# A change to a kernel

A Trainium2 kernel in Tile. Each change is traced through the code before it is run; then its result is given, and at the end why.

## The inputs

From the reference program:

~~~python
D_MODEL = 2048
BATCH = 1
SEQ = 256
DEPTH = 1
MEM_LEN = 256
EPS = 1e-6
SG_CHUNK = 128
SG_GROUPS = 8
SG_WIDTH = D_MODEL // 2
SG_GROUP_DIM = SG_WIDTH // SG_GROUPS
GLA_HEADS = 4
GLA_DK = D_MODEL // 2
GLA_DV = D_MODEL
GLA_HEAD_K = GLA_DK // GLA_HEADS
GLA_HEAD_V = GLA_DV // GLA_HEADS
GLA_GATE_RANK = 16
GLA_TAU = 16.0
GLA_CHUNK = 64
GLA_LOG_DECAY_MIN = -1.0
XA_HEADS = 4
XA_HEAD_DIM = 128
XA_WIDTH = XA_HEADS * XA_HEAD_DIM
D_FF = 5632
CONV_WIDTH = 3
IN_SPLITS = (2 * SG_WIDTH, GLA_DK, GLA_DK, GLA_DV, GLA_DV, GLA_GATE_RANK, D_MODEL, D_MODEL)
N_IN = 2 * SG_WIDTH + 2 * GLA_DK + 2 * GLA_DV + GLA_GATE_RANK + 2 * D_MODEL
kernel_name = 'hybrid_sgmlp_gla_xattn_convffn_block'
_drawn_inputs = setup_inputs
def setup_inputs(seed: int = 0) -> dict:
    key = jax.random.key(seed)
    ks = jax.random.split(key, 32)
    f32 = jnp.float32
    def nrm(k, shape, scale):
        return jax.random.normal(k, shape, f32) * scale
    def gain(k, shape):
        return 1.0 + 0.1 * jax.random.normal(k, shape, f32)
    L, D = DEPTH, D_MODEL
    return {
        'x': nrm(ks[0], (BATCH, SEQ, D), 1.0),
        'mem': nrm(ks[1], (BATCH, MEM_LEN, D), 1.0),
        'pre_norm_mix': gain(ks[2], (L, D)),
        'w_in': nrm(ks[3], (L, D, N_IN), D ** -0.5),
        'sg_ln_g': gain(ks[4], (L, SG_WIDTH)),
        'sg_ln_b': nrm(ks[5], (L, SG_WIDTH), 0.02),
        'sg_w': nrm(ks[6], (L, SG_GROUPS, SG_CHUNK, SG_CHUNK), SG_CHUNK ** -0.5),
        'sg_b': gain(ks[7], (L, SG_GROUPS, SG_CHUNK)),
        'gla_w_gate2': nrm(ks[8], (L, GLA_GATE_RANK, GLA_DK), GLA_GATE_RANK ** -0.5),
        'gla_b_gate': nrm(ks[9], (L, GLA_DK), 0.1),
        'gla_norm_g': gain(ks[10], (L, GLA_HEAD_V)),
        'w_proj_a': nrm(ks[11], (L, SG_WIDTH, D), SG_WIDTH ** -0.5),
        'w_proj_b': nrm(ks[12], (L, GLA_DV, D), GLA_DV ** -0.5),
        'w_out': nrm(ks[13], (L, D, D), D ** -0.5),
        'post_norm_mix': gain(ks[14], (L, D)),
        'pre_norm_xa': gain(ks[15], (L, D)),
        'mem_norm_g': gain(ks[16], (L, D)),
        'xa_wq': nrm(ks[17], (L, D, XA_WIDTH), D ** -0.5),
        'xa_wk': nrm(ks[18], (L, D, XA_WIDTH), D ** -0.5),
        'xa_wv': nrm(ks[19], (L, D, XA_WIDTH), D ** -0.5),
        'xa_wo': nrm(ks[20], (L, XA_WIDTH, D), XA_WIDTH ** -0.5),
        'post_norm_xa': gain(ks[21], (L, D)),
        'pre_norm_ffn': gain(ks[22], (L, D)),
        'ffn_w_up': nrm(ks[23], (L, D, 2 * D_FF), D ** -0.5),
        'ffn_conv_w': nrm(ks[24], (L, CONV_WIDTH, 2 * D_FF), CONV_WIDTH ** -0.5),
        'ffn_conv_b': nrm(ks[25], (L, 2 * D_FF), 0.02),
        'ffn_w_down': nrm(ks[26], (L, D_FF, D), D_FF ** -0.5),
        'post_norm_ffn': gain(ks[27], (L, D)),
    }
def setup_inputs(seed=0):
    import zlib
    import numpy as np
    out = dict(_drawn_inputs(seed))
    spreads = {}
    factors = {'sg_ln_b': 7.495, 'gla_b_gate': 2.765, 'ffn_conv_b': 4.082}
    for name, (base, spread) in spreads.items():
        noise = np.random.default_rng([zlib.crc32(name.encode()), seed]).standard_normal(out[name].shape)
        drawn = base * np.exp(spread * noise) if base else spread * noise
        out[name] = __import__('jax').numpy.asarray(drawn.astype(out[name].dtype))
    for name, factor in factors.items():
        out[name] = (out[name] * factor).astype(out[name].dtype)
    return out
~~~

## The kernel

This version passes the check below. Parts that the changes do not touch are left out, as marked.

~~~python
import math
from contextlib import ExitStack
import numpy as np
import concourse.bass as bass
import concourse.tile as tile
from concourse import mybir
from concourse._compat import with_exitstack
F32 = mybir.dt.float32
F32R = mybir.dt.float32r
AF = mybir.ActivationFunctionType
ALU = mybir.AluOpType
AX = mybir.AxisListType
P = 128
S = 256
NT = S // P
D = 2048
KD = D // P
SGW = 1024
SGG = 8
H = 4
DK = 1024
DV = 2048
HV = DV // H
XW = 512
FF = 5632
# ... lines 26 to 32 stand in the diff
C_SGB = C_CW + 3 * NJ
N_COLS = C_SGB + SGG
K_ID, K_M0, K_M1 = 0, P, 3 * P
N_CONST = 5 * P
@with_exitstack
def block_kernel(ctx: ExitStack, tc: tile.TileContext, a, out):
    nc = tc.nc
    def pool(stack, name, bufs=1, space=None, side=None):
        kw = {"space": space} if space is not None else {}
        if side is not None:
            kw["side"] = side
        return stack.enter_context(tc.tile_pool(name=name, bufs=bufs, **kw))
    const = pool(ctx, "const")
    wpool = pool(ctx, "wpool")
    psum = pool(ctx, "psum", 1, bass.MemoryType.PSUM)
    stat = pool(ctx, "stat", 4)
# ... lines 49 to 106 stand in the diff
            nc.vector.tensor_tensor(out=dst_lo, in0=src, in1=dst_hi.bitcast(F32), op=ALU.subtract)
        else:
# ... lines 109 to 131 stand in the diff
                           scale=cols[:, c0 + k:c0 + k + 1])
    def transp_split(src, t, dst, k0, name):
        tp = aux_psum(name)
        for i in range(4):
            nc.tensor.transpose(tp[:, i * P:(i + 1) * P], src[:, i * P:(i + 1) * P], ident)
        tv = tp.rearrange("p (k c) -> p k c", k=4)
        split_psum(dst[:, k0:k0 + 4, 0, t * P:(t + 1) * P], dst[:, k0:k0 + 4, 1, t * P:(t + 1) * P], tv)
    def load_tok(src, p, tag, name, bufs=2):
        ts = []
        for t in range(NT):
            x = p.tile([P, D], F32, tag=tag, bufs=bufs, name=f"{name}_{t}")
            nc.sync.dma_start(out=x, in_=src[t * P:(t + 1) * P, :])
            ts.append(x)
        return ts
    def bcast(p, src, n, tag, name):
# ... lines 147 to 234 stand in the diff
                        e = EK[:, f, :, :] if which == "k" else E1[:, f, 0:4:2, :]
                        nc.vector.tensor_tensor(
                            out=T[:, fi, 0:S].rearrange("p (a c) -> p a c", a=2),
                            in0=tq.rearrange("p (a c) -> p a c", a=2), in1=e, op=ALU.mult)
                        if which == "k":
                            nc.vector.tensor_tensor(out=T[:, fi, S:S + P], in0=tq[:, 0:P], in1=E1[:, f, 1, :], op=ALU.mult)
                        else:
                            nc.vector.tensor_tensor(out=T[:, fi, S:S + P], in0=tq[:, P:S], in1=E1[:, f, 3, :], op=ALU.mult)
                aps = aux_psum(f"att_{h}")
                for i, c in enumerate((0, P, S)):
# ... lines 245 to 326 stand in the diff
            sp = pool(st, "mg", side="right")
            for n in range(4):
                acc = [None] * NT
                for wm, wp, yT, K in ((a["w_ma"], a["w_pa"], yaT, SGW // P), (a["w_mb"], a["w_pb"], ybT, KD)):
                    ps = tok_block(wm, n, hT, KD, "m")
# ... lines 332 to 338 stand in the diff
                        pr = sp.tile([P, 512], F32, tag="pr", bufs=5, name=f"pr_{n}_{t}")
                        nc.vector.tensor_tensor(out=pr, in0=ps[t], in1=sgs[t], op=ALU.mult)
                        if acc[t] is None:
                            acc[t] = pr
                        else:
                            nc.vector.tensor_tensor(out=pr, in0=pr, in1=acc[t], op=ALU.add)
                            transp_split(pr, t, mT, 4 * n, f"mt_{n}_{t}")
    res = pool(ctx, "res", side="left")
    x3 = [res.tile([P, D], F32, name=f"x3_{t}") for t in range(NT)]
    with ExitStack() as xa:
        yp = pool(xa, "yp1", side="left")
        x2 = [yp.tile([P, D], F32, name=f"x2_{t}") for t in range(NT)]
        memT = yp.tile([P, KD, NT, S], F32R, name="memT")
# ... lines 352 to 361 stand in the diff
        kT = xp.tile([P, H, S], F32, name="kT")
        qT = xp.tile([P, H, S], F32, name="qT")
        vt = xp.tile([P, NT, XW], F32, name="vt")
        def head_feat(w, j, xT, dst, name):
            ps = feat_block(w, j, xT, name)
            tq = xp.tile([P, S], F32, tag="tq", bufs=2, name="tqx")
            nc.scalar.copy(out=tq, in_=ps[:, S:2 * S])
# ... lines 369 to 380 stand in the diff
                    h = 2 * h2 + i
                    nc.tensor.matmul(sps[:, i * S:(i + 1) * S], qT[:, h, t * P:(t + 1) * P], kT[:, h, :],
                                     start=True, stop=True)
# ... lines 384 to 394 stand in the diff
                for i in range(2):
                    nc.vector.tensor_scalar_mul(pn[:, i, :], pn[:, i, :], ri[:, i:i + 1])
                pns.append(pn)
        vps = tok_block(a["xa_wv"], 0, memT, KD, "xv")
        for t in range(NT):
            nc.scalar.copy(out=vt[:, t, :], in_=vps[t])
        oT = xp.tile([P, H, NT, S], F32R, name="oT")
        for h in range(H):
            tp = aux_psum(f"ptp_{h}")
            for m in range(NT):
                for t in range(NT):
                    nc.tensor.transpose(tp[:, (m * NT + t) * P:(m * NT + t + 1) * P],
                                        pns[t * 2 + h // 2][:, h % 2, m * P:(m + 1) * P], ident)
            pT = xp.tile([P, NT, S], F32, tag="pT", bufs=2, name=f"pT_{h}")
            nc.vector.tensor_copy(out=pT, in_=tp.rearrange("p (m s) -> p m s", m=2))
            ops = aux_psum(f"xo_{h}")
            for m in range(NT):
# ... lines 412 to 455 stand in the diff
    return np.ascontiguousarray(
        w.reshape(K // (ku * P), ku, P, N // 512, 512).transpose(3, 0, 2, 1, 4)
    ).reshape(N // 512, K // (ku * P), P, UW)
def _feat_layout(w):
    K, N = w.shape
    ku = UW // P
    return np.ascontiguousarray(
        w.reshape(K // (ku * P), ku, P, N // P, P).transpose(3, 0, 2, 1, 4)
    ).reshape(N // P, K // (ku * P), P, UW)
def _constants():
    i = np.arange(P)
    s, t = i[:, None], i[None, :]
    mid = (((t >= 64) & (s >= 64) & (s <= t)).astype(np.float32)
           - ((t < 64) & (s > t) & (s < 64)).astype(np.float32))
    after = (s > t).astype(np.float32)
    upto = (s <= t).astype(np.float32)
    return np.concatenate([np.eye(P, dtype=np.float32), mid, after, mid, upto], axis=1)
def kernel(**inputs):
# ... lines 474 to 477 left out
    o = np.cumsum([0, 2 * SGW, DK, DK, DV, DV, 16, D, D])
    part = {n: w_in[:, o[i]:o[i + 1]] for i, n in enumerate(("sg", "q", "k", "v", "og", "glr", "ma", "mb"))}
    gate2 = np.zeros((33, DK), np.float32)
    gate2[:16] = w["gla_w_gate2"][0]
    gate2[32] = w["gla_b_gate"][0]
    glr = np.zeros((D, P), np.float32)
    glr[:, :16] = part["glr"]
    def col(v):
        return v.reshape(-1, P).T
    cols = np.concatenate(
# ... lines 488 to 491 left out
        axis=1,
    )
    arrays = {
        "x": w["x"].reshape(S, D),
        "mem": w["mem"].reshape(S, D),
        "cols": cols,
        "kst": _constants(),
        "gate2": gate2,
        "sg_wT": w["sg_w"][0].transpose(2, 0, 1),
        "sg_ln_g": w["sg_ln_g"][0],
        "sg_ln_b": w["sg_ln_b"][0],
        "gla_norm_g": w["gla_norm_g"][0],
# ... lines 504 to 506 left out
        "w_glr": _feat_layout(glr),
        "w_q": _feat_layout(part["q"]),
        "w_k": _feat_layout(part["k"]),
        "xa_wq": _feat_layout(w["xa_wq"][0]),
        "xa_wk": _feat_layout(w["xa_wk"][0]),
        "w_up": _feat_layout(w["ffn_w_up"][0]),
        "w_v": _tok_layout(part["v"]),
        "w_og": _tok_layout(part["og"]),
        "w_sg": _tok_layout(part["sg"]),
        "w_ma": _tok_layout(part["ma"]),
        "w_mb": _tok_layout(part["mb"]),
        "w_pa": _tok_layout(w["w_proj_a"][0]),
        "w_pb": _tok_layout(w["w_proj_b"][0]),
        "w_o": _tok_layout(w["w_out"][0]),
        "xa_wv": _tok_layout(w["xa_wv"][0]),
        "xa_wo": _tok_layout(w["xa_wo"][0]),
        "w_dn": _tok_layout(w["ffn_w_down"][0]),
# ... lines 524 to 530 left out
    out = nc.dram_tensor("out_0", (S, D), F32, kind="ExternalOutput").ap()
# ... lines 532 to 535 left out
~~~

## The check

Each version is built for the chip and then run in the instruction-level simulator with its race detector on. The run must end, and the outputs must be finite and agree with the reference within bounds. A version can fail by a data race, a semaphore race, a deadlock, NaN or inf, wrong values, a read of memory that it has not written, or a refusal by the build. The simulator fills memory that was never written with NaN and refuses most reads of bytes that still belong to an earlier tile. Tile gives a tile its slot at its first write; tiles of one tag take their slots in the order in which the code first writes them, while other ready work may be reordered; a deadlock over slots is found when the kernel is built.

## Change 1, to the kernel above

~~~diff
--- before.py
+++ after.py
@@ -26,7 +26,8 @@
 KF = FF // P
 NJ = 2 * KF
 EPS = 1e-6
-UW = 1024
+UW = 2048
+HW = 1024
 C_MIX, C_XA, C_MEM, C_FFN = 0, KD, 2 * KD, 3 * KD
 C_CB = 4 * KD
 C_CW = C_CB + NJ
@@ -49,58 +50,95 @@
     cols = const.tile([P, N_COLS], F32, name="cols")
     kst = const.tile([P, N_CONST], F32, name="kst")
     neg_half = const.tile([P, 2], F32, name="neg_half")
+    ones = const.tile([P, P], F32, name="ones")
     nc.gpsimd.memset(neg_half, -0.5)
+    nc.gpsimd.memset(ones, 1.0)
     ident = kst[:, K_ID:K_ID + P]
     def mm_psum(name):
         return psum.tile([P, 512], F32, tag="mm", bufs=6, name=name)
     def aux_psum(name):
         return psum.tile([P, 512], F32, tag="aux", bufs=2, name=name)
-    def split_unit(src):
-        raw = wpool.tile([P, UW], F32, tag="raw", bufs=6, name="raw")
-        nc.sync.dma_start(out=raw, in_=src)
-        hi = wpool.tile([P, UW], F32R, tag="hi", bufs=3, name="hi")
-        lo = wpool.tile([P, UW], F32R, tag="lo", bufs=3, name="lo")
+    def split_half(raw):
+        hi = wpool.tile([P, HW], F32R, tag="hi", bufs=4, name="hi")
+        lo = wpool.tile([P, HW], F32R, tag="lo", bufs=4, name="lo")
         nc.scalar.copy(out=hi, in_=raw)
         nc.vector.tensor_tensor(out=lo, in0=raw, in1=hi.bitcast(F32), op=ALU.subtract)
         return hi, lo
-    def tok_block(w, n, xT, K, name):
+    def load_raw(src):
+        raw = wpool.tile([P, UW], F32, tag="raw", bufs=3, name="raw")
+        nc.sync.dma_start(out=raw, in_=src)
+        return [raw[:, i * HW:(i + 1) * HW] for i in range(UW // HW)]
+    def pieces(w, n, nu):
+        for u in range(nu):
+            for half in load_raw(w[n, u]):
+                yield split_half(half)
+    def tok_mm(ps, xT, k, t, wh, wl, first, last):
+        xh = xT[:, k, 0, t * P:(t + 1) * P]
+        xl = xT[:, k, 1, t * P:(t + 1) * P]
+        nc.tensor.matmul(ps, xh, wh, start=first, stop=False)
+        nc.tensor.matmul(ps, xl, wh, start=False, stop=False)
+        nc.tensor.matmul(ps, xh, wl, start=False, stop=last)
+    def tok_block(w, n, xT, K, name, srcs=None):
         ps = [mm_psum(f"{name}_{n}_{t}") for t in range(NT)]
-        ku = UW // 512
-        for u in range(K // ku):
-            hi, lo = split_unit(w[n, u])
-            for kk in range(ku):
-                k = u * ku + kk
-                wh = hi[:, kk * 512:(kk + 1) * 512]
-                wl = lo[:, kk * 512:(kk + 1) * 512]
-                for t in range(NT):
-                    xh = xT[:, k, 0, t * P:(t + 1) * P]
-                    xl = xT[:, k, 1, t * P:(t + 1) * P]
-                    nc.tensor.matmul(ps[t], xh, wh, start=k == 0, stop=False)
-                    nc.tensor.matmul(ps[t], xl, wh, start=False, stop=False)
-                    nc.tensor.matmul(ps[t], xh, wl, start=False, stop=k == K - 1)
+        kp = HW // 512
+        for i, (hi, lo) in enumerate(srcs if srcs is not None else pieces(w, n, K * 512 // UW)):
+            for kk in range(kp):
+                k = i * kp + kk
+                c = slice(kk * 512, (kk + 1) * 512)
+                for t in range(NT):
+                    tok_mm(ps[t], xT, k, t, hi[:, c], lo[:, c], k == 0, k == K - 1)
         return ps
+    def feat_piece(ps, xT, i, hi, lo):
+        kp = HW // P
+        for kk in range(kp):
+            k = i * kp + kk
+            c = slice(kk * P, (kk + 1) * P)
+            big = (ps, hi[:, c], xT[:, k, :, :])
+            small = (ps[:, S:2 * S], lo[:, c], xT[:, k, 0, :])
+            if k < KD - 1:
+                nc.tensor.matmul(*big, start=k == 0, stop=False)
+                nc.tensor.matmul(*small, start=False, stop=False)
+            else:
+                nc.tensor.matmul(*small, start=False, stop=False)
+                nc.tensor.matmul(*big, start=False, stop=True)
     def feat_block(w, j, xT, name):
         ps = mm_psum(f"{name}_{j}")
-        ku = UW // P
-        for u in range(KD // ku):
-            hi, lo = split_unit(w[j, u])
-            for kk in range(ku):
-                k = u * ku + kk
-                big = (ps, hi[:, kk * P:(kk + 1) * P], xT[:, k, :, :])
-                small = (ps[:, S:2 * S], lo[:, kk * P:(kk + 1) * P], xT[:, k, 0, :])
-                if k < KD - 1:
-                    nc.tensor.matmul(*big, start=k == 0, stop=False)
-                    nc.tensor.matmul(*small, start=False, stop=False)
-                else:
-                    nc.tensor.matmul(*small, start=False, stop=False)
-                    nc.tensor.matmul(*big, start=False, stop=True)
+        for i, (hi, lo) in enumerate(pieces(w, j, KD * P // UW)):
+            feat_piece(ps, xT, i, hi, lo)
         return ps
-    def rstd_of(ss, eps_scale, name):
+    def feat_pair(w, js, xT, name):
+        pss = [mm_psum(f"{name}_{j}") for j in js]
+        raws = [load_raw(w[j, 0]) for j in js]
+        for i in range(UW // HW):
+            for ps, raw in zip(pss, raws):
+                feat_piece(ps, xT, i, *split_half(raw[i]))
+        return pss
+    def rstd_of(ss, scale, name, out_=None):
         ms = stat.tile([P, 1], F32, tag="ms", name=f"ms_{name}")
-        nc.vector.tensor_scalar(out=ms, in0=ss, scalar1=eps_scale, scalar2=EPS, op0=ALU.mult, op1=ALU.add)
-        r = stat.tile([P, 1], F32, tag="rs", name=f"rs_{name}")
+        nc.vector.tensor_scalar(out=ms, in0=ss, scalar1=scale, scalar2=EPS, op0=ALU.mult, op1=ALU.add)
+        r = stat.tile([P, 1], F32, tag="rs", name=f"rs_{name}") if out_ is None else out_
         nc.gpsimd.tensor_tensor(out=r, in0=ms, in1=neg_half[:, 0:1], op=ALU.pow)
         return r
+    def row_rstd(xs, p, name):
+        rs = []
+        for t in range(NT):
+            ss4 = stat.tile([P, 4], F32, tag="ss4", name=f"ss4_{name}_{t}")
+            for n in range(4):
+                junk = p.tile([P, 512], F32, tag="junk", bufs=2, name=f"jk_{name}")
+                nc.scalar.activation(out=junk, in_=xs[t][:, n * 512:(n + 1) * 512], func=AF.Square,
+                                     accum_out=ss4[:, n:n + 1])
+            ss = stat.tile([P, 1], F32, tag="ss", name=f"ss_{name}_{t}")
+            nc.vector.reduce_sum(out=ss, in_=ss4, axis=AX.X)
+            r = const.tile([P, 1], F32, name=f"r_{name}_{t}")
+            rs.append(rstd_of(ss, 1.0 / D, f"{name}_{t}", r))
+        return rs
+    def row_bcast(rs, dst, name):
+        tp = aux_psum(f"rb_{name}")
+        for t in range(NT):
+            dg = stat.tile([P, P], F32, tag="dg", bufs=2, name=f"dg_{name}_{t}")
+            nc.vector.tensor_scalar_mul(dg, ident, rs[t])
+            nc.tensor.matmul(tp[:, t * P:(t + 1) * P], ones, dg, start=True, stop=True)
+        nc.scalar.copy(out=dst, in_=tp[:, 0:S])
     def split_psum(dst_hi, dst_lo, src, scale=None):
         if scale is None:
             nc.scalar.copy(out=dst_hi, in_=src)
@@ -109,23 +147,14 @@
             nc.scalar.activation(out=dst_hi, in_=src, func=AF.Copy, scale=scale)
             nc.vector.scalar_tensor_tensor(
                 out=dst_lo, in0=src, scalar=scale, in1=dst_hi.bitcast(F32), op0=ALU.mult, op1=ALU.subtract)
-    def norm_T(xs, c0, dst, name):
-        dgs = []
-        for t in range(NT):
-            ss = stat.tile([P, 1], F32, tag="ss", name=f"ss_{name}_{t}")
-            junk = dst[:, t * 4:(t + 1) * 4].rearrange("p a b c -> p (a b c)")
-            nc.scalar.activation(out=junk, in_=xs[t], func=AF.Square, accum_out=ss)
-            r = rstd_of(ss, 1.0 / D, f"{name}_{t}")
-            dg = stat.tile([P, P], F32, tag="dg", name=f"dg_{name}_{t}")
-            nc.vector.tensor_scalar_mul(dg, ident, r)
-            dgs.append(dg)
+    def gain_T(xs, c0, dst, name):
         for k2 in range(KD // 2):
-            tp = aux_psum(f"ntp_{name}_{k2}")
+            tp = mm_psum(f"ntp_{name}_{k2}")
             for kk in range(2):
                 for t in range(NT):
                     k = 2 * k2 + kk
-                    nc.tensor.matmul(tp[:, (kk * NT + t) * P:(kk * NT + t + 1) * P],
-                                     xs[t][:, k * P:(k + 1) * P], dgs[t], start=True, stop=True)
+                    nc.tensor.transpose(tp[:, (kk * NT + t) * P:(kk * NT + t + 1) * P],
+                                        xs[t][:, k * P:(k + 1) * P], ident)
             for kk in range(2):
                 k = 2 * k2 + kk
                 split_psum(dst[:, k, 0, :], dst[:, k, 1, :], tp[:, kk * S:(kk + 1) * S],
@@ -147,88 +176,204 @@
         b = p.tile([P, n], F32, tag=tag, name=name)
         nc.sync.dma_start(out=b, in_=src.partition_broadcast(P))
         return b
-    def post_norm(w, xT, K, xs, gbc, ygs, p, name):
+    def post_norm(w, xT, K, xs, gbc, ygs, p, name, groups, done=None):
         ss4 = [stat.tile([P, 4], F32, tag="ss4", name=f"ss4_{name}_{t}") for t in range(NT)]
-        for n in range(4):
-            ps = tok_block(w, n, xT, K, name)
-            for t in range(NT):
-                sl = slice(n * 512, (n + 1) * 512)
-                junk = p.tile([P, 512], F32, tag="junk", bufs=2, name=f"jk_{name}")
-                nc.scalar.activation(out=junk, in_=ps[t], func=AF.Square, accum_out=ss4[t][:, n:n + 1])
-                nc.vector.tensor_tensor(out=ygs[t][:, sl], in0=ps[t], in1=gbc[:, sl], op=ALU.mult)
-        outs = []
-        for t in range(NT):
+        def leave(ps, n, t):
+            sl = slice(n * 512, (n + 1) * 512)
+            junk = p.tile([P, 512], F32, tag="junk", bufs=2, name=f"jk_{name}")
+            nc.scalar.activation(out=junk, in_=ps, func=AF.Square, accum_out=ss4[t][:, n:n + 1])
+            nc.vector.tensor_tensor(out=ygs[t][:, sl], in0=ps, in1=gbc[:, sl], op=ALU.mult)
+        def finish(t):
             ss = stat.tile([P, 1], F32, tag="ss", name=f"ssy_{name}_{t}")
             nc.vector.reduce_sum(out=ss, in_=ss4[t], axis=AX.X)
             r = rstd_of(ss, 1.0 / D, f"y{name}_{t}")
-            nc.vector.scalar_tensor_tensor(
-                out=ygs[t], in0=ygs[t], scalar=r, in1=xs[t], op0=ALU.mult, op1=ALU.add)
-            outs.append(ygs[t])
-        return outs
+            for n in range(4):
+                sl = slice(n * 512, (n + 1) * 512)
+                nc.vector.scalar_tensor_tensor(
+                    out=ygs[t][:, sl], in0=ygs[t][:, sl], scalar=r, in1=xs[t][:, sl], op0=ALU.mult, op1=ALU.add)
+                if done is not None:
+                    done(t, sl)
+        for ns in groups:
+            last = 3 in ns
+            if len(ns) == 1:
+                ps = tok_block(w, ns[0], xT, K, name)
+                for t in range(NT):
+                    leave(ps[t], ns[0], t)
+                if last:
+                    for t in range(NT):
+                        finish(t)
+            else:
+                held = [list(pieces(w, n, K * 512 // UW)) for n in ns]
+                for t in range(NT):
+                    for n, hl in zip(ns, held):
+                        ps = mm_psum(f"{name}_{n}_{t}")
+                        for k in range(K):
+                            hi, lo = hl[k // 2]
+                            c = slice(k % 2 * 512, (k % 2 + 1) * 512)
+                            tok_mm(ps, xT, k, t, hi[:, c], lo[:, c], k == 0, k == K - 1)
+                        leave(ps, n, t)
+                    if last:
+                        finish(t)
     mt = ctx.enter_context(ExitStack())
     with ExitStack() as mix:
         mp = pool(mix, "mp", side="left")
         hT = mp.tile([P, KD, NT, S], F32R, name="hT")
+        yaT = mp.tile([P, SGW // P, NT, S], F32R, name="yaT")
+        gl = mix.enter_context(ExitStack())
+        ep = pool(gl, "gexp", side="right")
+        E1 = ep.tile([P, 8, 4, P], F32, name="E1")
+        EK = ep.tile([P, 8, 2, P], F32, name="EK")
+        rbc = ep.tile([P, S], F32, name="rbc")
+        glr = ep.tile([33, S], F32, name="glr")
+        gate2 = ep.tile([33, DK], F32, name="gate2")
+        kr = ep.tile([P, 4, P], F32R, name="kr")
         with ExitStack() as st:
-            sp = pool(st, "sp0", side="right")
-            xs = load_tok(a["x"], sp, "x0", "x0")
-            nc.sync.dma_start(out=cols, in_=a["cols"])
-            nc.sync.dma_start(out=kst, in_=a["kst"])
-            norm_T(xs, C_MIX, hT, "mix")
-        ybT = mp.tile([P, KD, NT, S], F32R, name="ybT")
-        with ExitStack() as st:
-            gp = pool(st, "gla", side="right")
-            qk = st.enter_context(ExitStack())
-            ep = pool(qk, "gexp", side="right")
-            gate2 = ep.tile([33, DK], F32, name="gate2")
+            sp = pool(st, "sg", side="right")
+            bst = [sp.tile([P, 2, 6], F32, tag="bst", bufs=2, name=f"bst_{t}") for t in range(NT)]
+            vv = [sp.tile([P, SGW], F32, tag="vv", bufs=2, name=f"vv_{t}") for t in range(NT)]
+            uu = [sp.tile([P, SGW], F32, tag="uu", bufs=2, name=f"uu_{t}") for t in range(NT)]
+            sgw = sp.tile([P, SGG, P], F32, name="sgw")
+            with ExitStack() as st2:
+                xp0 = pool(st2, "sp0", side="right")
+                xh = [[xp0.tile([P, HW], F32, name=f"x0_{t}_{i}") for i in range(2)] for t in range(NT)]
+                def load_x(i):
+                    for t in range(NT):
+                        nc.sync.dma_start(out=xh[t][i], in_=a["x"][t * P:(t + 1) * P, i * HW:(i + 1) * HW])
+                nc.sync.dma_start(out=kst, in_=a["kst"])
+                nc.sync.dma_start(out=cols, in_=a["cols"])
+                first = [wpool.tile([P, UW], F32, tag="raw", bufs=3, name="raw") for _ in range(2)]
+                def load_first(u, i):
+                    c = slice(i * HW, (i + 1) * HW)
+                    nc.sync.dma_start(out=first[u][:, c], in_=a["w_sg"][2, u, :, c])
+                load_first(0, 0)
+                load_x(0)
+                load_first(0, 1)
+                load_x(1)
+                load_first(1, 0)
+                load_first(1, 1)
+                def first_pieces():
+                    for r in first:
+                        for i in range(2):
+                            yield split_half(r[:, i * HW:(i + 1) * HW])
+                    for u in (2, 3):
+                        for half in load_raw(a["w_sg"][2, u]):
+                            yield split_half(half)
+                class XV:
+                    def __init__(self, t):
+                        self.t = t
+                    def __getitem__(self, ix):
+                        c = ix[1]
+                        i = c.start // HW
+                        return xh[self.t][i][ix[0], c.start - i * HW:c.stop - i * HW]
+                xv = [XV(t) for t in range(NT)]
+                gain_T(xv, C_MIX, hT, "mix")
+                ps = tok_block(a["w_sg"], 2, hT, KD, "sg", first_pieces())
+                rs = row_rstd(xv, xp0, "mix")
+                row_bcast(rs, rbc, "mix")
             nc.sync.dma_start(out=gate2, in_=a["gate2"])
-            gnbc = bcast(gp, a["gla_norm_g"], HV, "gnbc", "gnbc")
+            nc.sync.dma_start(out=sgw, in_=a["sg_wT"])
+            nc.gpsimd.affine_select(
+                out=sgw, in_=sgw, pattern=[[0, SGG], [1, P]], compare_op=ALU.is_ge,
+                fill=0.0, base=0, channel_multiplier=-1)
+            lng = bcast(sp, a["sg_ln_g"], SGW, "lng", "lng")
+            lnb = bcast(sp, a["sg_ln_b"], SGW, "lnb", "lnb")
+            def sg_v(ps, n):
+                for t in range(NT):
+                    sl = slice((n - 2) * 512, (n - 1) * 512)
+                    nc.scalar.activation(out=vv[t][:, sl], in_=ps[t], func=AF.Gelu, scale=rs[t])
+                    nc.vector.bn_stats(out=bst[t][:, n - 2, :], in_=vv[t][:, sl])
+            def sg_u(ps, n):
+                for t in range(NT):
+                    nc.scalar.activation(out=uu[t][:, n * 512:(n + 1) * 512], in_=ps[t], func=AF.Gelu, scale=rs[t])
+            sg_v(ps, 2)
+            sg_v(tok_block(a["w_sg"], 3, hT, KD, "sg"), 3)
+            for t in range(NT):
+                mv = stat.tile([P, 2], F32, tag="mv", name=f"mv_{t}")
+                nc.vector.bn_aggr(out=mv, in_=bst[t])
+                r = rstd_of(mv[:, 1:2], 1.0, f"ln_{t}")
+                nc.vector.tensor_scalar(out=vv[t], in0=vv[t], scalar1=mv[:, 0:1], scalar2=r,
+                                        op0=ALU.subtract, op1=ALU.mult)
+                nc.vector.tensor_tensor(out=vv[t], in0=vv[t], in1=lng, op=ALU.mult)
+                nc.vector.tensor_tensor(out=vv[t], in0=vv[t], in1=lnb, op=ALU.add)
             ps = feat_block(a["w_glr"], 0, hT, "glr")
-            glr = ep.tile([33, S], F32, name="glr")
-            tmpg = ep.tile([32, S], F32, name="tmpg")
+            tmpg = sp.tile([32, S], F32, name="tmpg")
             nc.scalar.copy(out=tmpg, in_=ps[0:32, S:2 * S])
-            nc.vector.tensor_tensor(out=glr[0:32, :], in0=ps[0:32, 0:S], in1=tmpg, op=ALU.add)
+            nc.vector.tensor_tensor(out=tmpg, in0=ps[0:32, 0:S], in1=tmpg, op=ALU.add)
+            nc.vector.tensor_tensor(out=glr[0:32, :], in0=tmpg, in1=rbc[0:32, :], op=ALU.mult)
             nc.vector.memset(glr[32:33, :], 1.0)
-            E1 = ep.tile([P, 8, 4, P], F32, name="E1")
-            EK = ep.tile([P, 8, 2, P], F32, name="EK")
+            sg_u(tok_block(a["w_sg"], 0, hT, KD, "sg"), 0)
             with ExitStack() as st2:
                 lp = pool(st2, "lp", side="right")
-                la = lp.tile([P, NT * 2, 512], F32, name="la")
-                mn = lp.tile([P, NT * 2, 512], F32, name="mn")
+                nc.scalar.copy(out=kr, in_=kst[:, K_M0:K_M0 + 4 * P].rearrange("p (a c) -> p a c", a=4))
+                lh = lp.tile([P, NT * 2, 512], F32R, name="lh")
+                ll = lp.tile([P, NT * 2, 512], F32R, name="ll")
+                las, mns = [], []
                 for t in range(NT):
                     for n in range(2):
-                        i = t * 2 + n
-                        gps = mm_psum(f"gate_{i}")
+                        gps = aux_psum(f"gate_{t}_{n}")
                         nc.tensor.matmul(gps, glr[:, t * P:(t + 1) * P], gate2[:, n * 512:(n + 1) * 512],
                                          start=True, stop=True)
-                        nc.scalar.activation(out=la[:, i, :], in_=gps, func=AF.Abs)
-                        nc.vector.tensor_scalar_min(mn[:, i, :], gps, 0.0)
-                nc.scalar.activation(out=la, in_=la, func=AF.Exp, scale=-1.0)
-                nc.scalar.activation(out=la, in_=la, func=AF.Ln, bias=1.0)
-                nc.vector.tensor_tensor(out=la, in0=mn, in1=la, op=ALU.subtract)
-                nc.vector.tensor_scalar(out=la, in0=la, scalar1=1.0 / 16.0, scalar2=-1.0, op0=ALU.mult, op1=ALU.max)
+                        la = lp.tile([P, 512], F32, tag="la", bufs=4, name="la")
+                        mn = lp.tile([P, 512], F32, tag="mn", bufs=4, name="mn")
+                        nc.scalar.activation(out=la, in_=gps, func=AF.Abs)
+                        nc.vector.tensor_scalar_min(mn, gps, 0.0)
+                        las.append(la)
+                        mns.append(mn)
+                for la in las:
+                    nc.scalar.activation(out=la, in_=la, func=AF.Exp, scale=-1.0)
+                for la in las:
+                    nc.scalar.activation(out=la, in_=la, func=AF.Ln, bias=1.0)
+                for i, (la, mn) in enumerate(zip(las, mns)):
+                    nc.vector.tensor_tensor(out=la, in0=mn, in1=la, op=ALU.subtract)
+                    nc.vector.tensor_scalar(out=la, in0=la, scalar1=1.0 / 16.0, scalar2=-1.0,
+                                            op0=ALU.mult, op1=ALU.max)
+                    nc.scalar.copy(out=lh[:, i, :], in_=la)
+                    nc.vector.tensor_tensor(out=ll[:, i, :], in0=la, in1=lh[:, i, :].bitcast(F32), op=ALU.subtract)
                 for f in range(8):
-                    eps_ = aux_psum(f"cum_{f}")
+                    cps = aux_psum(f"cum_{f}")
                     for t in range(NT):
-                        nc.tensor.matmul(
-                            eps_[:, t * S:(t + 1) * S],
-                            la[:, t * 2 + f // 4, (f % 4) * P:(f % 4 + 1) * P],
-                            kst[:, K_M0 + t * 2 * P:K_M0 + (t + 1) * 2 * P],
-                            start=True, stop=True)
-                    nc.scalar.activation(out=E1[:, f, :, :], in_=eps_.rearrange("p (a c) -> p a c", a=4), func=AF.Exp)
+                        i, c = t * 2 + f // 4, slice((f % 4) * P, (f % 4 + 1) * P)
+                        for part in (lh, ll):
+                            nc.tensor.matmul(cps[:, t * S:(t + 1) * S], part[:, i, c], kr[:, 2 * t:2 * t + 2, :],
+                                             start=part is lh, stop=part is ll)
+                    nc.scalar.activation(out=E1[:, f, :, :], in_=cps.rearrange("p (a c) -> p a c", a=4), func=AF.Exp)
                     nc.scalar.activation(out=EK[:, f, :, :],
-                                         in_=eps_.rearrange("p (a b c) -> p a b c", a=2, b=2)[:, :, 0, :],
+                                         in_=cps.rearrange("p (a b c) -> p a b c", a=2, b=2)[:, :, 0, :],
                                          func=AF.Exp, scale=-1.0)
-            ATs = []
+                    for t in range(NT):
+                        rb = rbc[:, t * P:(t + 1) * P]
+                        for e in (E1[:, f, 2 * t, :], E1[:, f, 2 * t + 1, :], EK[:, f, t, :]):
+                            nc.vector.tensor_tensor(out=e, in0=e, in1=rb, op=ALU.mult)
+            sg_u(tok_block(a["w_sg"], 1, hT, KD, "sg"), 1)
+            for n in (0, 1):
+                for t in range(NT):
+                    sps = aux_psum(f"sps_{n}_{t}")
+                    for i in range(4):
+                        g = n * 4 + i
+                        nc.tensor.matmul(sps[:, i * P:(i + 1) * P], sgw[:, g, :], vv[t][:, g * P:(g + 1) * P],
+                                         start=True, stop=True)
+                    ya = sp.tile([P, 512], F32, tag="ya", bufs=2, name=f"ya_{n}_{t}")
+                    for i in range(4):
+                        g = n * 4 + i
+                        nc.vector.scalar_tensor_tensor(
+                            out=ya[:, i * P:(i + 1) * P], in0=sps[:, i * P:(i + 1) * P],
+                            scalar=cols[:, C_SGB + g:C_SGB + g + 1], in1=uu[t][:, g * P:(g + 1) * P],
+                            op0=ALU.add, op1=ALU.mult)
+                    transp_split(ya, t, yaT, 4 * n, f"yat_{n}_{t}")
+        ap_ = pool(mix, "atp", side="left")
+        gnbc = bcast(ap_, a["gla_norm_g"], HV, "gnbc", "gnbc")
+        ATs = []
+        with ExitStack() as st:
+            qp = pool(st, "qkp", side="right")
             for h in range(H):
-                QT = ep.tile([P, 2, S + P], F32, tag="QT", bufs=2, name=f"QT_{h}")
-                KT = ep.tile([P, 2, S + P], F32, tag="KT", bufs=2, name=f"KT_{h}")
+                QT = qp.tile([P, 2, S + P], F32, tag="QT", bufs=2, name=f"QT_{h}")
+                KT = qp.tile([P, 2, S + P], F32, tag="KT", bufs=2, name=f"KT_{h}")
                 for fi in range(2):
                     f = 2 * h + fi
                     for which, w, T in (("k", a["w_k"], KT), ("q", a["w_q"], QT)):
                         sc = 1.0 if which == "k" else 1.0 / 16.0
                         ps = feat_block(w, f, hT, which)
-                        tq = ep.tile([P, S], F32, tag="tq", bufs=2, name="tq")
+                        tq = qp.tile([P, S], F32, tag="tq", bufs=2, name="tq")
                         nc.scalar.activation(out=tq, in_=ps[:, S:2 * S], func=AF.Copy, scale=sc)
                         nc.vector.scalar_tensor_tensor(
                             out=tq, in0=ps[:, 0:S], scalar=sc, in1=tq, op0=ALU.mult, op1=ALU.add)
@@ -245,82 +390,43 @@
                     for kk in range(2):
                         nc.tensor.matmul(aps[:, i * P:(i + 1) * P], KT[:, kk, c:c + P], QT[:, kk, c:c + P],
                                          start=kk == 0, stop=kk == 1)
-                AT = gp.tile([P, 3, P], F32, tag="AT", bufs=4, name=f"AT_{h}")
+                AT = qp.tile([P, 3, P], F32, tag="AT", bufs=2, name=f"AT_{h}")
                 nc.scalar.copy(out=AT, in_=aps[:, 0:3 * P].rearrange("p (a c) -> p a c", a=3))
                 nc.gpsimd.affine_select(
                     out=AT[:, 0:2, :], in_=AT[:, 0:2, :], pattern=[[0, 2], [1, P]], compare_op=ALU.is_ge,
                     fill=0.0, base=0, channel_multiplier=-1)
-                ATs.append(AT)
-            qk.close()
+                AS = ap_.tile([P, 2, 3, P], F32R, name=f"AS_{h}")
+                split_psum(AS[:, 0, :, :], AS[:, 1, :, :], AT)
+                ATs.append(AS)
+        gl.close()
+        bp = pool(mix, "ybp", side="left")
+        ybT = bp.tile([P, KD, NT, S], F32R, name="ybT")
+        with ExitStack() as st:
+            gp = pool(st, "gla", side="right")
             for h in range(H):
                 vps = tok_block(a["w_v"], h, hT, KD, "v")
                 vs = []
                 for t in range(NT):
-                    v = gp.tile([P, HV], F32, tag="v", bufs=4, name=f"v_{h}_{t}")
-                    nc.scalar.copy(out=v, in_=vps[t])
+                    v = gp.tile([P, 2, HV], F32R, tag="v", bufs=4, name=f"v_{h}_{t}")
+                    split_psum(v[:, 0, :], v[:, 1, :], vps[t], scale=rs[t])
                     vs.append(v)
                 ogps = tok_block(a["w_og"], h, hT, KD, "og")
                 for t in range(NT):
                     g = gp.tile([P, HV], F32, tag="g", bufs=3, name=f"g_{h}_{t}")
-                    nc.scalar.activation(out=g, in_=ogps[t], func=AF.Silu)
+                    nc.scalar.activation(out=g, in_=ogps[t], func=AF.Silu, scale=rs[t])
                     nc.vector.tensor_tensor(out=g, in0=g, in1=gnbc, op=ALU.mult)
                     ops = aux_psum(f"o_{h}_{t}")
-                    if t == 0:
-                        nc.tensor.matmul(ops, ATs[h][:, 0, :], vs[0], start=True, stop=True)
-                    else:
-                        nc.tensor.matmul(ops, ATs[h][:, 2, :], vs[0], start=True, stop=False)
-                        nc.tensor.matmul(ops, ATs[h][:, 1, :], vs[1], start=False, stop=True)
+                    terms = [(0, 0)] if t == 0 else [(2, 0), (1, 1)]
+                    mms = [(ATs[h][:, ia, b, :], vs[sb][:, iv, :])
+                           for b, sb in terms for ia, iv in ((0, 0), (1, 0), (0, 1))]
+                    for i, (l, r) in enumerate(mms):
+                        nc.tensor.matmul(ops, l, r, start=i == 0, stop=i == len(mms) - 1)
                     yb = gp.tile([P, HV], F32, tag="yb", bufs=3, name=f"yb_{h}_{t}")
                     ss = stat.tile([P, 1], F32, tag="ss", name=f"sso_{h}_{t}")
                     nc.scalar.activation(out=yb, in_=ops, func=AF.Square, accum_out=ss)
                     r = rstd_of(ss, 1.0 / HV, f"o_{h}_{t}")
                     nc.vector.scalar_tensor_tensor(out=yb, in0=ops, scalar=r, in1=g, op0=ALU.mult, op1=ALU.mult)
                     transp_split(yb, t, ybT, 4 * h, f"ybt_{h}_{t}")
-        yp_ = pool(mix, "yap", side="left")
-        yaT = yp_.tile([P, SGW // P, NT, S], F32R, name="yaT")
-        with ExitStack() as st:
-            sp = pool(st, "sg", side="right")
-            sgw = sp.tile([P, SGG, P], F32, name="sgw")
-            nc.sync.dma_start(out=sgw, in_=a["sg_wT"])
-            nc.gpsimd.affine_select(
-                out=sgw, in_=sgw, pattern=[[0, SGG], [1, P]], compare_op=ALU.is_ge,
-                fill=0.0, base=0, channel_multiplier=-1)
-            lng = bcast(sp, a["sg_ln_g"], SGW, "lng", "lng")
-            lnb = bcast(sp, a["sg_ln_b"], SGW, "lnb", "lnb")
-            vv = [sp.tile([P, SGW], F32, tag="vv", bufs=2, name=f"vv_{t}") for t in range(NT)]
-            uu = [sp.tile([P, SGW], F32, tag="uu", bufs=2, name=f"uu_{t}") for t in range(NT)]
-            bst = [sp.tile([P, 2, 6], F32, tag="bst", bufs=2, name=f"bst_{t}") for t in range(NT)]
-            for n in (2, 3):
-                ps = tok_block(a["w_sg"], n, hT, KD, "sg")
-                for t in range(NT):
-                    nc.scalar.activation(out=vv[t][:, (n - 2) * 512:(n - 1) * 512], in_=ps[t], func=AF.Gelu)
-                    nc.vector.bn_stats(out=bst[t][:, n - 2, :], in_=vv[t][:, (n - 2) * 512:(n - 1) * 512])
-            for t in range(NT):
-                mv = stat.tile([P, 2], F32, tag="mv", name=f"mv_{t}")
-                nc.vector.bn_aggr(out=mv, in_=bst[t])
-                r = rstd_of(mv[:, 1:2], 1.0, f"ln_{t}")
-                nc.vector.tensor_scalar(out=vv[t], in0=vv[t], scalar1=mv[:, 0:1], scalar2=r,
-                                        op0=ALU.subtract, op1=ALU.mult)
-                nc.vector.tensor_tensor(out=vv[t], in0=vv[t], in1=lng, op=ALU.mult)
-                nc.vector.tensor_tensor(out=vv[t], in0=vv[t], in1=lnb, op=ALU.add)
-            for n in (0, 1):
-                ps = tok_block(a["w_sg"], n, hT, KD, "sg")
-                for t in range(NT):
-                    nc.scalar.activation(out=uu[t][:, n * 512:(n + 1) * 512], in_=ps[t], func=AF.Gelu)
-                for t in range(NT):
-                    sps = aux_psum(f"sps_{n}_{t}")
-                    for i in range(4):
-                        g = n * 4 + i
-                        nc.tensor.matmul(sps[:, i * P:(i + 1) * P], sgw[:, g, :], vv[t][:, g * P:(g + 1) * P],
-                                         start=True, stop=True)
-                    ya = sp.tile([P, 512], F32, tag="ya", bufs=2, name=f"ya_{n}_{t}")
-                    for i in range(4):
-                        g = n * 4 + i
-                        nc.vector.scalar_tensor_tensor(
-                            out=ya[:, i * P:(i + 1) * P], in0=sps[:, i * P:(i + 1) * P],
-                            scalar=cols[:, C_SGB + g:C_SGB + g + 1], in1=uu[t][:, g * P:(g + 1) * P],
-                            op0=ALU.add, op1=ALU.mult)
-                    transp_split(ya, t, yaT, 4 * n, f"yat_{n}_{t}")
         mpool = pool(mt, "mtp", side="right")
         mT = mpool.tile([P, KD, NT, S], F32R, name="mT")
         with ExitStack() as st:
@@ -332,7 +438,7 @@
                     sgs = []
                     for t in range(NT):
                         sg = sp.tile([P, 512], F32, tag="sgm", bufs=3, name=f"sgm_{n}_{t}")
-                        nc.scalar.activation(out=sg, in_=ps[t], func=AF.Sigmoid)
+                        nc.scalar.activation(out=sg, in_=ps[t], func=AF.Sigmoid, scale=rs[t])
                         sgs.append(sg)
                     ps = tok_block(wp, n, yT, K, "p")
                     for t in range(NT):
@@ -352,10 +458,13 @@
         with ExitStack() as st:
             sp = pool(st, "sp1", side="right")
             gbc = bcast(yp, a["post_norm_mix"], D, "gbc", "gbc_mix")
+            ms = load_tok(a["mem"], sp, "xin", "mem")
+            rm = row_rstd(ms, yp, "mem")
+            for t in range(NT):
+                nc.vector.tensor_scalar_mul(ms[t], ms[t], rm[t])
+            gain_T(ms, C_MEM, memT, "mem")
             xs = load_tok(a["x"], sp, "xr", "xr")
-            ms = load_tok(a["mem"], sp, "xin", "mem")
-            norm_T(ms, C_MEM, memT, "mem")
-            post_norm(a["w_o"], mT, KD, xs, gbc, x2, yp, "mix")
+            post_norm(a["w_o"], mT, KD, xs, gbc, x2, yp, "mix", [(0,), (1,), (2,), (3,)])
         mt.close()
         xp = pool(xa, "xa", side="right")
         hT = xp.tile([P, KD, NT, S], F32R, name="h2T")
@@ -369,12 +478,14 @@
             nc.vector.tensor_tensor(out=dst[:, j, :], in0=ps[:, 0:S], in1=tq, op=ALU.add)
         for j in range(H):
             head_feat(a["xa_wk"], j, memT, kT, "xk")
-        norm_T(x2, C_XA, hT, "xa")
+        gain_T(x2, C_XA, hT, "xa")
+        rx = row_rstd(x2, yp, "xa")
         for j in range(H):
             head_feat(a["xa_wq"], j, hT, qT, "xq")
         pns = []
-        sc = 128 ** -0.5
         for t in range(NT):
+            rsc = stat.tile([P, 1], F32, tag="rsc", name="rsc")
+            nc.vector.tensor_scalar_mul(rsc, rx[t], 128 ** -0.5)
             for h2 in range(2):
                 sps = aux_psum(f"sc_{t}_{h2}")
                 for i in range(2):
@@ -384,11 +495,11 @@
                 sv = sps.rearrange("p (h m) -> p h m", h=2)
                 mx = stat.tile([P, 2], F32, tag="mx", name="mx")
                 nc.vector.reduce_max(out=mx, in_=sv, axis=AX.X)
-                nc.vector.tensor_scalar_mul(mx, mx, -sc)
+                nc.vector.tensor_scalar(out=mx, in0=mx, scalar1=rsc, scalar2=-1.0, op0=ALU.mult, op1=ALU.mult)
                 pn = xp.tile([P, 2, S], F32, tag="pn", bufs=4, name=f"pn_{t}_{h2}")
                 sm = stat.tile([P, 2], F32, tag="sm", name="sm")
                 for i in range(2):
-                    nc.scalar.activation(out=pn[:, i, :], in_=sv[:, i, :], func=AF.Exp, scale=sc,
+                    nc.scalar.activation(out=pn[:, i, :], in_=sv[:, i, :], func=AF.Exp, scale=rsc,
                                          bias=mx[:, i:i + 1], accum_out=sm[:, i:i + 1])
                 ri = stat.tile([P, 2], F32, tag="ri", name="ri")
                 nc.vector.reciprocal(out=ri, in_=sm)
@@ -412,44 +523,49 @@
                 nc.tensor.matmul(ops[:, 0:S], vt[:, m, h * P:(h + 1) * P], pT[:, m, :], start=m == 0, stop=m == NT - 1)
             split_psum(oT[:, h, 0, :], oT[:, h, 1, :], ops[:, 0:S])
         gbc = bcast(yp, a["post_norm_xa"], D, "gbc", "gbc_xa")
-        post_norm(a["xa_wo"], oT, H, x2, gbc, x3, yp, "xa")
+        post_norm(a["xa_wo"], oT, H, x2, gbc, x3, yp, "xa", [(0,), (1,), (2, 3)])
     with ExitStack() as ff:
         fp = pool(ff, "ff", side="right")
         act = fp.tile([P, KF, NT, S], F32R, name="act")
         with ExitStack() as up:
             hp = pool(up, "hp", side="left")
             hT = hp.tile([P, KD, NT, S], F32R, name="h3T")
-            norm_T(x3, C_FFN, hT, "ffn")
+            rb3 = hp.tile([P, S], F32, name="rb3")
+            gain_T(x3, C_FFN, hT, "ffn")
             tp_ = pool(up, "tp_", side="right")
-            for i in range(KF):
-                cs = []
-                for j in (i, KF + i):
-                    ps = feat_block(a["w_up"], j, hT, "up")
-                    hd = tp_.tile([P, S + 2], F32, tag="hd", bufs=3, name="hd")
-                    cv = tp_.tile([P, S], F32, tag="cv", bufs=4, name="cv")
-                    lo_ = tp_.tile([P, S], F32, tag="lo_", bufs=2, name="lo_")
-                    nc.gpsimd.memset(hd[:, 0:2], 0.0)
-                    nc.scalar.copy(out=lo_, in_=ps[:, S:2 * S])
-                    nc.vector.tensor_tensor(out=hd[:, 2:], in0=ps[:, 0:S], in1=lo_, op=ALU.add)
-                    w0 = C_CW + 3 * j
-                    nc.scalar.activation(out=cv, in_=hd[:, 2:], func=AF.Identity,
-                                         scale=cols[:, w0 + 2:w0 + 3], bias=cols[:, C_CB + j:C_CB + j + 1])
-                    nc.vector.scalar_tensor_tensor(out=cv, in0=hd[:, 1:S + 1], scalar=cols[:, w0 + 1:w0 + 2],
-                                                   in1=cv, op0=ALU.mult, op1=ALU.add)
-                    nc.vector.scalar_tensor_tensor(out=cv, in0=hd[:, 0:S], scalar=cols[:, w0:w0 + 1],
-                                                   in1=cv, op0=ALU.mult, op1=ALU.add)
-                    cs.append(cv)
-                gl = tp_.tile([P, S], F32, tag="gl", bufs=2, name="gl")
-                nc.scalar.activation(out=gl, in_=cs[0], func=AF.Gelu_apprx_tanh)
-                nc.vector.tensor_tensor(out=gl, in0=gl, in1=cs[1], op=ALU.mult)
-                split_psum(act[:, i, 0, :], act[:, i, 1, :], gl)
+            def conv(ps, j):
+                hd = tp_.tile([P, S + 2], F32, tag="hd", bufs=2, name="hd")
+                cv = tp_.tile([P, S], F32, tag="cv", bufs=3, name="cv")
+                lo_ = tp_.tile([P, S], F32, tag="lo_", bufs=2, name="lo_")
+                nc.gpsimd.memset(hd[:, 0:2], 0.0)
+                nc.scalar.copy(out=lo_, in_=ps[:, S:2 * S])
+                nc.vector.tensor_tensor(out=lo_, in0=ps[:, 0:S], in1=lo_, op=ALU.add)
+                nc.vector.tensor_tensor(out=hd[:, 2:], in0=lo_, in1=rb3, op=ALU.mult)
+                w0 = C_CW + 3 * j
+                nc.scalar.activation(out=cv, in_=hd[:, 2:], func=AF.Identity,
+                                     scale=cols[:, w0 + 2:w0 + 3], bias=cols[:, C_CB + j:C_CB + j + 1])
+                nc.vector.scalar_tensor_tensor(out=cv, in0=hd[:, 1:S + 1], scalar=cols[:, w0 + 1:w0 + 2],
+                                               in1=cv, op0=ALU.mult, op1=ALU.add)
+                nc.vector.scalar_tensor_tensor(out=cv, in0=hd[:, 0:S], scalar=cols[:, w0:w0 + 1],
+                                               in1=cv, op0=ALU.mult, op1=ALU.add)
+                return cv
+            def glu(i, cs):
+                gt = tp_.tile([P, S], F32, tag="gl", bufs=2, name="gl")
+                nc.scalar.activation(out=gt, in_=cs[0], func=AF.Gelu_apprx_tanh)
+                nc.vector.tensor_tensor(out=gt, in0=gt, in1=cs[1], op=ALU.mult)
+                split_psum(act[:, i, 0, :], act[:, i, 1, :], gt)
+            pss = feat_pair(a["w_up"], (0, KF), hT, "up")
+            row_bcast(row_rstd(x3, tp_, "ffn"), rb3, "ffn")
+            glu(0, [conv(pss[0], 0), conv(pss[1], KF)])
+            for i in range(1, KF):
+                glu(i, [conv(feat_block(a["w_up"], j, hT, "up"), j) for j in (i, KF + i)])
         with ExitStack() as dn:
             yp = pool(dn, "yp2", side="left")
             gbc = bcast(yp, a["post_norm_ffn"], D, "gbc", "gbc_ffn")
             y = [yp.tile([P, D], F32, name=f"y_{t}") for t in range(NT)]
-            post_norm(a["w_dn"], act, KF, x3, gbc, y, yp, "ffn")
-            for t in range(NT):
-                nc.sync.dma_start(out=out[t * P:(t + 1) * P, :], in_=y[t])
+            def store(t, sl):
+                nc.sync.dma_start(out=out[t * P:(t + 1) * P, sl], in_=y[t][:, sl])
+            post_norm(a["w_dn"], act, KF, x3, gbc, y, yp, "ffn", [(0,), (1,), (2,), (3,)], store)
 def _tok_layout(w):
     K, N = w.shape
     ku = UW // 512
~~~

### Trace

1. Hunks in order.
 - `UW` becomes 2048 and `HW` is 1024.
 - `ones` is added. `raw` becomes 3 x [P,2048], and `hi`/`lo` get 4 buffers each.
 - `pieces`, `tok_mm`, `feat_piece`, `feat_pair`, `row_rstd` and `row_bcast` are new.
 - `norm_T` becomes `gain_T` on tag `mm`, with no row scale.
 - `post_norm` takes groups and stores slices.
 - The sg phase moves first. Pools `gexp`, `sg`, `sp0`, `lp`, `atp`, `qkp`, `ybp` are rearranged. The decay, attention and v products use split F32R.
 - mem is scaled in place, the xa scores take `rsc`, and the ffn gets `rb3`.

2. Do the layouts follow `UW`? `_feat_layout` has ku=16, so `w[j,0]` is the only unit for K=2048, and `KD * P // UW` = 1. `_tok_layout` has ku=4, so `K * 512 // UW` is 4 for KD, 1 for H, 11 for KF and 2 for the 8-chunk projection. With `kp` = 2, the KF case yields 22 pieces, and the last k is 21*2+1 = 43 = K-1. Every division is exact.

3. Can the raw slots block at the start? `first[0]` and `first[1]` take slots 0 and 1. Unit 2 takes slot 2. Unit 3 waits for the reads of `first[0]`, which `split_half` issued two pieces earlier. Those reads need only their own loads and free hi/lo slots, so the chain runs forward.

4. Does the held group exhaust hi/lo? `[(0,), (1,), (2, 3)]` is used with K=4: one unit, hence two pieces, for each of two columns. Four `hi` and four `lo` are live against `bufs=4`. Both raws fit within 3. For K=4, `hl[k // 2]` is index 0,0,1,1. PSUM uses one `mm` tile at a time. No fifth piece is requested before the last use.

5. Is the deferred row scale right? `hT` now holds x times gain. `sg`, `v`, `og` and the mixing gates get `scale=rs[t]` on token partitions. The gate low-rank product has tokens on columns and is multiplied by `rbc[0:32, :]`. For q and k, E1 index 2t and 2t+1 and EK index t are multiplied by `rb` of t. The reads are q with 0:4:2, k block 0 with index 1, and q block 1 with index 3; every factor matches the token block it meets. In xa the maximum becomes -max*rsc while the exponent uses `scale=rsc`. rsc is positive, so the shift is consistent. mem is scaled before `gain_T(ms, ...)`.

6. Is `row_bcast` correct? ones.T @ diag(r) puts r[n] in every partition. The second `start=True` in the bank clears bits over the bank but not data (the Trainium skill's "PSUM — Partial Sum Buffer"), and the first product is already complete. `rb3` is written before `conv` reads it. `ones` is written by the memset.

7. `XV`: n=1 has start 512, index 0, stop 1024; n=2 has start 1024, index 1, local 0:512. No slice crosses a half. The x tiles are fully loaded by `load_x(0)` and `load_x(1)`.

8. The decay split: `kr` takes columns 128 to 640 of `kst` as four 128-blocks. `kr[:, 2 * t:2 * t + 2, :]` gives mid/after, then mid/upto, as before. `lh` starts the accumulation and `ll` stops it. The constants are 0 and ±1, exact in F32R. Both operands of each such matmul are F32R.

9. Space is close, so it is formed in bytes per partition, with rows rounded to 32 B. Permanent pools:
 - const: 1696 (`cols`, 424 columns) + 2560 + 32 + 512 + eight r tiles 256 = 5056.
 - wpool: 3*8192 + 4*4096 + 4*4096 = 57344.
 - stat: nine small tags at 128 = 1152, plus `dg` 1024 = 2176.
 Together 64576.

10. What is the budget? The skill's "SBUF — State Buffer" puts trn2 at 224 KiB active less a 16 KiB descriptor scratch, about 208 KiB = 212992 B. The old ffn phase was 56512 + 16384 + 90112 + 32768 + 11360 = 207136, which fits, in line with the version that passes.

11. sg phase with `lp` open:
 - mp: 32768 + 16384 = 49152.
 - gexp: 16384 + 8192 + 1024 + 1024 + 4096 + 2048 = 32768.
 - sg: 128 + 8192 + 8192 + 12288 + 1024 + 4096 = 33920.
 - lp: 8192*4 = 32768.
 The total is 213184, 192 B above 212992. Without the rounding it is 212008, which fits. This phase alone does not decide.

12. Merge phase: 64576 + 49152 + atp 14336 + ybp 32768 + mtp 32768 + mg 16384 = 209984, inside. xa phase: 64576 + 16384 + yp1 61440 + xa 67584 = 209984, inside. The mix post norm: 64576 + 16384 + 61440 + 32768 + 32768 = 207936, inside.

13. ffn up phase. The live pools are const, wpool, stat, `res`, `ff`, `hp` and `tp_`.
 - res: two [P,2048] = 16384.
 - act: 44*2*256*4 = 90112.
 - hp: 32768 + `rb3` 1024 = 33792.
 - tp_: hd 2*1056, cv 3*1024, lo_ 2048, gl 2048, junk 2*2048 = 13376.
 The sum is 64576 + 16384 + 90112 + 33792 + 13376 = 218240 B, or 213.1 KiB.

14. Could something in that sum be absent? `act` is filled while `hT` is read, x3 is read later by the down projection, and wpool and const belong to `ctx`. The four largest items alone are 57344 + 90112 + 32768 + 16384 = 196608, leaving 16384 for the rest. The rest needs 21632, or 20440 with no rounding. It is therefore 4 to 5 KiB over under either rounding. Cutting `hd` and `cv` saved 2080 B, while hi/lo added 8192, `junk` 4096 and `rb3` 1024.

15. One reservation: the construction of the core object is among the lines left out, and so is any scratch size set there. With a smaller scratch the sum would fit.

16. Down phase: 64576 + 16384 + 90112 + yp2 28672 = 199744, inside. The slice stores follow their own writes in `done(t, sl)`.

17. Weighing: arithmetic, slots, accumulation flags and scales all close. The one open fault is the allocation in the ffn up phase, about 5 KiB beyond the stated usable space, with the sg phase at the edge too. It would be met at build time, before any run. The forecast is a refusal for lack of SBUF space, tempered by the unseen scratch setting.

Verdict before the run: the build refuses it (chance of passing: 40 in 100).

### Result

The version was refused by the build.

~~~text
ValueError: Not enough space for pool "lp" with 32 kb per partition, max_allocated=0 in MemoryType.SB. There was 31.65625 kb per partition left
  Pool allocated at kernel.py:45
  line 649, in kernel: block_kernel(tc, aps, out)
~~~

## Trying a fix

Steps 11 and 13 found this shortage. Pool `lp` wants 32 KiB (32768 B), but 31.65625 KiB (32416 B) is left, 352 short; step 11 counted 192, so 160 more are unavailable. The ffn up phase then likely exceeds by 5408 B. Both phases need their scratch tiles trimmed.

~~~diff
--- before.py
+++ after.py
@@ -297,8 +297,7 @@
                 nc.vector.tensor_tensor(out=vv[t], in0=vv[t], in1=lnb, op=ALU.add)
             ps = feat_block(a["w_glr"], 0, hT, "glr")
-            tmpg = sp.tile([32, S], F32, name="tmpg")
-            nc.scalar.copy(out=tmpg, in_=ps[0:32, S:2 * S])
-            nc.vector.tensor_tensor(out=tmpg, in0=ps[0:32, 0:S], in1=tmpg, op=ALU.add)
-            nc.vector.tensor_tensor(out=glr[0:32, :], in0=tmpg, in1=rbc[0:32, :], op=ALU.mult)
+            nc.scalar.copy(out=glr[0:32, :], in_=ps[0:32, S:2 * S])
+            nc.vector.tensor_tensor(out=glr[0:32, :], in0=ps[0:32, 0:S], in1=glr[0:32, :], op=ALU.add)
+            nc.vector.tensor_tensor(out=glr[0:32, :], in0=glr[0:32, :], in1=rbc[0:32, :], op=ALU.mult)
             nc.vector.memset(glr[32:33, :], 1.0)
             sg_u(tok_block(a["w_sg"], 0, hT, KD, "sg"), 0)
@@ -533,13 +532,11 @@
             rb3 = hp.tile([P, S], F32, name="rb3")
             gain_T(x3, C_FFN, hT, "ffn")
-            tp_ = pool(up, "tp_", side="right")
             def conv(ps, j):
                 hd = tp_.tile([P, S + 2], F32, tag="hd", bufs=2, name="hd")
                 cv = tp_.tile([P, S], F32, tag="cv", bufs=3, name="cv")
-                lo_ = tp_.tile([P, S], F32, tag="lo_", bufs=2, name="lo_")
                 nc.gpsimd.memset(hd[:, 0:2], 0.0)
-                nc.scalar.copy(out=lo_, in_=ps[:, S:2 * S])
-                nc.vector.tensor_tensor(out=lo_, in0=ps[:, 0:S], in1=lo_, op=ALU.add)
-                nc.vector.tensor_tensor(out=hd[:, 2:], in0=lo_, in1=rb3, op=ALU.mult)
+                nc.scalar.copy(out=cv, in_=ps[:, S:2 * S])
+                nc.vector.tensor_tensor(out=cv, in0=ps[:, 0:S], in1=cv, op=ALU.add)
+                nc.vector.tensor_tensor(out=hd[:, 2:], in0=cv, in1=rb3, op=ALU.mult)
                 w0 = C_CW + 3 * j
                 nc.scalar.activation(out=cv, in_=hd[:, 2:], func=AF.Identity,
@@ -556,5 +553,8 @@
                 split_psum(act[:, i, 0, :], act[:, i, 1, :], gt)
             pss = feat_pair(a["w_up"], (0, KF), hT, "up")
-            row_bcast(row_rstd(x3, tp_, "ffn"), rb3, "ffn")
+            with ExitStack() as sq:
+                jp = pool(sq, "sq3", side="right")
+                row_bcast(row_rstd(x3, jp, "ffn"), rb3, "ffn")
+            tp_ = pool(up, "tp_", side="right")
             glu(0, [conv(pss[0], 0), conv(pss[1], KF)])
             for i in range(1, KF):
~~~

Dropping `tmpg` frees 1024 B, leaving 672 spare with `lp` open. In the ffn, reusing `cv` for `lo_` frees 2048 and closing the `junk` pool before `tp_` frees 4096: 218240 becomes 212096, 736 below the inferred 212832. Other phases stay at or below 209984. The reused tiles are read before being overwritten. The narrow margins and code never yet run are the remaining risks. Chance of passing: 82 in 100.

The patched version passed the check.

The build and run confirm that the patch cures the fault; it was not run on a chip. Of the two steps that the try names, only step 11 counts the shortage of the message; step 13 counts the ffn up phase, which the message does not mention. The hunks were not tested apart, so the inferred 212832 B total and the ffn overflow stay arithmetic, though the ffn hunks trim that phase to 212096 B. Given up: `lo_`'s two buffers, so `cv` is held longer, and `tp_` overlapping the `junk` squares, whose bytes it may now reuse. The groups, the split products and `hi`/`lo` depths stay.

## Why change 1 failed

A pool must fit whole in what the pools live at its opening leave; the message reports that `lp` did not. A 32-partition tile such as `tmpg` still takes its bytes on every partition, which is why dropping it helps. Before the change `sg` opened only after `gla`, `gexp` and `lp` had closed, and `lp` held just `la` and `mn`, 16384 B. No printed line explains the 160 B.

On a chip. The build refuses this version, so no program exists and nothing reaches a chip.

The trace in hindsight. The forecast was right. Step 11 held the deciding count but closed with "This phase alone does not decide"; it does. Step 17's "one open fault" in the ffn up phase is false: `lp` is refused first. Step 3's "two pieces earlier" is false: the last read of `first[0]` belongs to piece 1, counted from 0, and unit 3 is loaded just before piece 6. Step 14's "4 to 5 KiB over" is 5248 B with rounding and 4056 without. Step 15 rested on left-out lines; the result settles its doubt, since the space is not larger than assumed. Step 13's sum recounts correctly; whether the build would refuse that phase too was not run.

To carry over. When a change moves phases and nests pools, sum the live pools at each pool opening in execution order, with small tiles rounded up, and treat a rounded sum above the limit, even by a few hundred bytes, as a likely refusal, not as undecided.
